# A change to a kernel

A Trainium2 kernel in Tile. Each change is traced through the code before it is run; then its result is given, and at the end why.

## The inputs

From the reference program:

~~~python
D_MODEL = 1024
BATCH = 1
SEQ = 512
DEPTH = 2
PLE_DIM = 256
HEAD_DIM = 64
SB_WIDTH = D_MODEL // 4
SB_HEADS = SB_WIDTH // HEAD_DIM
MLA_WIDTH = D_MODEL // 2
MLA_HEADS = MLA_WIDTH // HEAD_DIM
MLA_NOPE_DIM = 64
MLA_ROPE_DIM = 32
MLA_V_DIM = HEAD_DIM
MLA_Q_RANK = 384
MLA_KV_RANK = 256
CONV_WIDTH = D_MODEL // 4
CONV_K = 3
MIX_WIDTH = SB_WIDTH + MLA_WIDTH + CONV_WIDTH
IN_SIZES = (SB_WIDTH, SB_WIDTH, SB_WIDTH,
            MLA_Q_RANK, MLA_KV_RANK, MLA_ROPE_DIM,
            CONV_WIDTH, CONV_WIDTH, CONV_WIDTH)
IN_WIDTH = sum(IN_SIZES)
D_FF = 2816
Q_BLOCK = 128
ROPE_BASE = 10000.0
EPS = 1e-6
NEG_INF = -1e30
kernel_name = "hybrid_sb_mla_shortconv_macaron"
_drawn_inputs = setup_inputs
def setup_inputs(seed: int = 0) -> dict:
    key = jax.random.key(seed)
    ks = iter(jax.random.split(key, 32))
    def dense(shape, fan_in):
        return jax.random.normal(next(ks), shape, jnp.float32) * fan_in ** -0.5
    def gain(dim):
        return 1.0 + 0.05 * jax.random.normal(next(ks), (DEPTH, dim), jnp.float32)
    x = jax.random.normal(next(ks), (BATCH, SEQ, D_MODEL), jnp.float32)
    p = jax.random.normal(next(ks), (DEPTH, BATCH, SEQ, PLE_DIM), jnp.float32)
    offsets = jax.random.randint(next(ks), (BATCH, 1), 0, 1024, dtype=jnp.int32)
    positions = offsets + jnp.arange(SEQ, dtype=jnp.int32)[None, :]
    return {
        "x": x, "p": p, "positions": positions,
        "g_ffn1_pre": gain(D_MODEL),
        "w1_gate": dense((DEPTH, D_MODEL, D_FF), D_MODEL),
        "w1_up": dense((DEPTH, D_MODEL, D_FF), D_MODEL),
        "w1_down": dense((DEPTH, D_FF, D_MODEL), D_FF),
        "g_ffn1_post": gain(D_MODEL),
        "g_mix_pre": gain(D_MODEL),
        "w_in": dense((DEPTH, D_MODEL, IN_WIDTH), D_MODEL),
        "g_mla_q": gain(MLA_Q_RANK),
        "w_mla_uq": dense((DEPTH, MLA_Q_RANK, MLA_HEADS * (MLA_NOPE_DIM + MLA_ROPE_DIM)), MLA_Q_RANK),
        "g_mla_kv": gain(MLA_KV_RANK),
        "w_mla_ukv": dense((DEPTH, MLA_KV_RANK, MLA_HEADS * (MLA_NOPE_DIM + MLA_V_DIM)), MLA_KV_RANK),
        "w_conv": dense((DEPTH, CONV_K, CONV_WIDTH), CONV_K),
        "w_out": dense((DEPTH, MIX_WIDTH, D_MODEL), MIX_WIDTH),
        "g_mix_post": gain(D_MODEL),
        "g_ffn2_pre": gain(D_MODEL),
        "w2_gate": dense((DEPTH, D_MODEL, D_FF), D_MODEL),
        "w2_up": dense((DEPTH, D_MODEL, D_FF), D_MODEL),
        "w2_down": dense((DEPTH, D_FF, D_MODEL), D_FF),
        "g_ffn2_post": gain(D_MODEL),
        "g_ple_pre": gain(D_MODEL),
        "w_ple_gate": dense((DEPTH, D_MODEL, D_MODEL), D_MODEL),
        "w_ple_proj": dense((DEPTH, PLE_DIM, D_MODEL), PLE_DIM),
        "g_ple_post": gain(D_MODEL),
    }
def setup_inputs(seed=0):
    import zlib
    import numpy as np
    out = dict(_drawn_inputs(seed))
    spreads = {}
    factors = {'g_mla_q': 7.994, 'g_mla_kv': 5.278, 'g_ffn2_post': 2.95, 'g_ple_pre': 3.971}
    for name, (base, spread) in spreads.items():
        noise = np.random.default_rng([zlib.crc32(name.encode()), seed]).standard_normal(out[name].shape)
        drawn = base * np.exp(spread * noise) if base else spread * noise
        out[name] = __import__('jax').numpy.asarray(drawn.astype(out[name].dtype))
    for name, factor in factors.items():
        out[name] = (out[name] * factor).astype(out[name].dtype)
    return out
~~~

## The kernel

This version passes the check below. Lines that stand in the diff are not repeated here, as marked.

~~~python
import math
from contextlib import ExitStack
import numpy as np
import concourse.bass as bass
import concourse.tile as tile
from concourse import mybir
from concourse._compat import with_exitstack
F32 = mybir.dt.float32
F32R = mybir.dt.float32r
I32 = mybir.dt.int32
AF = mybir.ActivationFunctionType
ALU = mybir.AluOpType
PSUM = bass.MemoryType.PSUM
P = 128
S = 512
D = 1024
DEPTH = 2
NK = D // P
DFF = 2816
NF = DFF // P
TB = S // P
# ... lines 22 to 37 stand in the diff
    ("ffn1_pre", 8), ("ffn1_post", 8), ("mix_pre", 8), ("mix_post", 8),
    ("ffn2_pre", 8), ("ffn2_post", 8), ("ple_pre", 8), ("ple_post", 8),
    ("mla_q", 3), ("mla_kv", 2), ("conv", 6),
):
    G_COLS[_name] = _n
    _n += _w
G_N = _n
C_ID, C_MS, C_MM, C_TRI, C_ONE, C_COL = 0, 128, 256, 384, 512, 640
C_N = 644
_TWO_PI = 2 * math.pi
def _centered(v):
    return v - _TWO_PI * round(v / _TWO_PI)
def _constants():
    c = np.zeros((P, C_N), np.float32)
    i = np.arange(P)
    c[:, C_ID:C_ID + P] = np.eye(P)
    c[:, C_MS:C_MS + P] = np.where(i[:, None] >= i[None, :], NEG, 0.0)
    c[:, C_MM:C_MM + P] = np.where(i[None, :] > i[:, None], NEG, 0.0)
    c[:, C_TRI:C_TRI + P] = np.where(i[:, None] >= i[None, :], -1.0, 0.0)
    c[:, C_ONE:C_ONE + P] = -1.0
    c[:, C_COL] = (10000.0 ** (-(i % 16) / 16.0)).astype(np.float32)
    c[:, C_COL + 1] = np.where(i % 32 < 16, -1.0, 1.0)
    c[:, C_COL + 2] = math.pi / 2
    c[:, C_COL + 3] = 1.0
    return c
@with_exitstack
def hybrid_trunk(ctx: ExitStack, tc: tile.TileContext, a: dict, out: bass.AP):
    nc = tc.nc
    V, A, T, G = nc.vector, nc.scalar, nc.tensor, nc.gpsimd
    cst = ctx.enter_context(tc.tile_pool(name="cst", bufs=1))
    wp = ctx.enter_context(tc.tile_pool(name="wp", bufs=WBUFS))
    sp = ctx.enter_context(tc.tile_pool(name="sp", bufs=1))
    tp = ctx.enter_context(tc.tile_pool(name="tp", bufs=3))
    ps = ctx.enter_context(tc.tile_pool(name="ps", bufs=1, space=PSUM))
    def slot(dt=F32, name="s", tag="s"):
        return sp.tile([P, S], dt, tag=tag, name=name, bufs=SLOTS[tag])
    def aslot(dt=F32, name="a"):
        return slot(dt, name, "a")
    turn, dense = [0], [DENSE]
    def bank(name="ps", tag=None):
        if tag is None:
            tag = dense[0][turn[0] % len(dense[0])]
            turn[0] += 1
        return ps.tile([P, S], F32, tag=tag, name=name, bufs=BANKS[tag])
    def f(ap):
        return ap.bitcast(F32)
    def split(src, tag="s"):
        h, lo = slot(F32R, "h", tag), slot(F32R, "l", tag)
        A.copy(out=h, in_=src)
        V.tensor_tensor(out=lo, in0=src, in1=f(h), op=ALU.subtract)
        return h, lo
    x = [cst.tile([P, S], F32, name=f"x{k}") for k in range(NK)]
    for k in range(NK):
        nc.sync.dma_start(out=x[k], in_=a["x"][:, k, :])
    gains = cst.tile([P, DEPTH, G_N], F32, name="gains")
    nc.scalar.dma_start(out=gains, in_=a["small"])
    con = cst.tile([P, 4], F32, name="con")
    nc.scalar.dma_start(out=con, in_=a["const"][:, C_COL:C_COL + 4])
    ones_col = con[:, 3:4]
    ident = cst.tile([P, P], F32, name="ident")
    nc.scalar.dma_start(out=ident, in_=a["const"][:, C_ID:C_ID + P])
    tri = slot(name="tri")
    nc.scalar.dma_start(out=tri, in_=a["const"][:, C_MS:C_MS + 4 * P])
    conr = cst.tile([P, 5 * P], F32R, name="conr")
    A.copy(out=conr[:, 0:P], in_=ident)
    A.copy(out=conr[:, P:5 * P], in_=tri)
    ident_r = conr[:, C_ID:C_ID + P]
    masks_r = conr[:, C_MS:C_MS + P]
    maskm_r = conr[:, C_MM:C_MM + P]
    ntri_r = conr[:, C_TRI:C_TRI + P]
    nones_r = conr[:, C_ONE:C_ONE + P]
    half = cst.tile([P, DEPTH, 2, 8], F32, name="half")
    for l in range(DEPTH):
        for i, n in enumerate(("ffn1_post", "ffn2_post")):
            V.tensor_scalar(out=half[:, l, i, :], in0=gains[:, l, G_COLS[n]:G_COLS[n] + 8],
                            scalar1=0.5, scalar2=None, op0=ALU.mult)
# ... lines 114 to 162 stand in the diff
    class Squares:
        def __init__(self):
            self.acc, self.last, self.n = None, None, 0
        def add(self, src):
            sq = slot(name="sq")
            A.activation(out=sq, in_=src, func=AF.Square)
            if self.last is not None:
                if self.acc is None:
                    self.acc = self.last
                else:
                    G.tensor_tensor(out=self.acc, in0=self.acc, in1=self.last, op=ALU.add)
            self.last = sq
        def tiles(self):
            return [self.acc, self.last]
    def norm_in(l, name, update=None):
        hs, ls = [], []
        sq = Squares()
        if update is not None:
            update(0)
        for k in range(NK):
            g = gain(l, name, k)
            h, lo = slot(F32R, "xh"), slot(F32R, "xl")
            A.activation(out=h, in_=x[k], func=AF.Copy, scale=g)
            if update is not None and k + 1 < NK:
                update(k + 1)
            V.scalar_tensor_tensor(out=lo, in0=x[k], scalar=g, in1=f(h), op0=ALU.mult, op1=ALU.subtract)
            hs.append(h)
            ls.append(lo)
            sq.add(x[k])
        rt, rbp = rstd(sq.tiles(), D)
        rb = slot(name="rb")
        A.copy(out=rb, in_=rbp)
        return hs, ls, rt, rb
    def post(ys, sq, gcol, nxt):
        _, rbp = rstd(sq.tiles(), D)
        rb = slot(name="rbs")
        A.copy(out=rb, in_=rbp)
        def update(k):
            t = slot(name="t")
            if k % 2:
                G.tensor_tensor(out=t, in0=ys[k], in1=rb, op=ALU.mult)
            else:
                V.tensor_tensor(out=t, in0=ys[k], in1=rb if k else rbp, op=ALU.mult)
            V.scalar_tensor_tensor(out=x[k], in0=t, scalar=gcol(k), in1=x[k], op0=ALU.mult, op1=ALU.add)
            if nxt is None:
                nc.sync.dma_start(out=out[:, k, :], in_=x[k])
        if nxt is None:
            for k in range(NK):
                update(k)
            return None
        return norm_in(*nxt, update=update)
    def evac_y(m, o, sq):
        y = slot(name="y")
        sq.add(o)
        if m == NK - 1:
            A.copy(out=y, in_=o)
        else:
            V.tensor_copy(out=y, in_=o)
        return y
    def ffn(l, idx, state, nxt, before_post=None, early=None):
        xh, xl, rt, rb = state
        hid = []
        for m in range(NF):
            if m == 2 and early is not None:
# ... lines 227 to 250 stand in the diff
    def trig():
        posi = slot(I32, "posi")
        nc.scalar.dma_start(out=posi, in_=a["positions"].to_broadcast([P, S]))
        inv = con[:, 0:1]
        sign = con[:, 1:2]
        hpi = con[:, 2:3]
        M35, M23 = 1.5 * 2.0**35, 1.5 * 2.0**23
        c1 = round(_TWO_PI * 1024) / 1024
        c2 = _TWO_PI - c1
        t1, t0 = _centered(2.0**22), _centered(2.0**12)
        t1a, t0a = round(t1 * 1024) / 1024, round(t0 * 1024) / 1024
        def ts(o, i, s1, op0, s2=None, op1=ALU.bypass):
            V.tensor_scalar(out=o, in0=i, scalar1=s1, scalar2=s2, op0=op0, op1=op1)
        def fma(o, i, s, j):
            V.scalar_tensor_tensor(out=o, in0=i, scalar=s, in1=j, op0=ALU.mult, op1=ALU.add)
        ang, a1, a0, m1, m0, sm, n, r = (slot(name=q) for q in ("ang", "a1", "a0", "m1", "m0", "sm", "nn", "r"))
        V.tensor_copy(out=ang, in_=posi)
        ts(ang, ang, inv, ALU.mult)
        ts(a1, ang, M35, ALU.add, M35, ALU.subtract)
        V.tensor_tensor(out=a0, in0=ang, in1=a1, op=ALU.subtract)
        ts(m1, a1, 2.0**-22, ALU.mult, M23, ALU.add)
        ts(m1, m1, M23, ALU.subtract)
        ts(a1, a1, 2.0**-12, ALU.mult)
        fma(m0, m1, -1024.0, a1)
        ts(sm, m1, t1a, ALU.mult)
        fma(sm, m0, t0a, sm)
        V.tensor_tensor(out=n, in0=sm, in1=a0, op=ALU.add)
        ts(n, n, 1 / _TWO_PI, ALU.mult, M23, ALU.add)
        ts(n, n, M23, ALU.subtract)
        fma(r, n, -c1, sm)
        V.tensor_tensor(out=r, in0=r, in1=a0, op=ALU.add)
        fma(r, n, -c2, r)
        fma(r, m1, t1 - t1a, r)
        fma(r, m0, t0 - t0a, r)
        ts(n, r, 1 / _TWO_PI, ALU.mult, M23, ALU.add)
        ts(n, n, M23, ALU.subtract)
        fma(r, n, -c1, r)
        fma(r, n, -c2, r)
        lim = float(np.nextafter(np.float32(math.pi), np.float32(0)))
        ts(r, r, lim, ALU.min, -lim, ALU.max)
        A.activation(out=sin, in_=r, func=AF.Sin, scale=sign)
        V.scalar_tensor_tensor(out=r, in0=r, scalar=-1.0, in1=r, op0=ALU.mult, op1=ALU.max)
        A.activation(out=cos, in_=r, func=AF.Sin, scale=-1.0, bias=hpi)
    swap = [(i + 16) % 32 for i in range(32)]
    def sb_head(h, q, k, v, mix):
        pr, r0 = h // 2, 64 * (h % 2)
        rows = slice(r0, r0 + 64)
        qh, ql = q[pr]
        kh, kl = k[pr]
        vh, vl = v
        groups = (((1, 0), (3, 384)), ((2, 0),), ((0, 0),))
        widths = (512, 256, 512)
        where, zj = {}, {}
        sph, spl, wh, wl, z = [], [], [], [], []
        def scores(n):
            z.append(bank("z", "z"))
            for j, c0 in groups[n]:
                where[j] = (n, c0)
                zj[j] = z[n][:, c0:c0 + S - j * P]
                ks = slice(j * P, (j + 1) * P)
                qs = slice(j * P, S)
                T.matmul(zj[j][:, 0:P], ident_r, masks_r, start=c0 == 0, stop=False, skip_group_check=True)
                T.matmul(zj[j], kh[rows, ks], qh[rows, qs], start=False, stop=False, skip_group_check=True)
                T.matmul(zj[j], kh[rows, ks], ql[rows, qs], start=False, stop=False, skip_group_check=True)
                T.matmul(zj[j], kl[rows, ks], qh[rows, qs], start=False, stop=True, skip_group_check=True)
# ... lines 316 to 328 stand in the diff
            for j, _ in groups[n]:
                for j2 in range(j, TB):
                    b, c0 = where[j2]
                    w = S - j2 * P
                    lhs = ntri_r if j2 == j else nones_r
                    o = zj[j][:, (j2 - j) * P:]
                    for t in (sph, spl):
                        T.matmul(o, lhs, t[b][:, c0:c0 + w], start=False, stop=True, skip_group_check=True)
        def weights(n):
            w = widths[n]
            e, hh, ll = aslot(name="w"), aslot(F32R, "wh"), aslot(F32R, "wl")
            A.activation(out=e[:, :w], in_=z[n][:, :w], func=AF.Exp)
            A.copy(out=hh[:, :w], in_=e[:, :w])
            G.tensor_tensor(out=ll[:, :w], in0=e[:, :w], in1=f(hh[:, :w]), op=ALU.subtract)
            wh.append(hh)
            wl.append(ll)
        scores(0)
        scores(1)
        softplus(0)
        softplus(1)
        scores(2)
        after(0)
        after(1)
        softplus(2)
        weights(0)
        weights(1)
        after(2)
        weights(2)
        pv(wh, wl, where, vh, vl, pr, rows, mix)
    def pv(wh, wl, where, vh, vl, pr, rows, mix):
        o = bank("pv", "v")
        for j in range(TB):
            bnk, c0 = where[j]
            w = S - j * P
            vc = slice(pr * P, (pr + 1) * P)
            mm3(o[:, j * P:], vh[j][:, vc], vl[j][:, vc], wh[bnk][:, c0:c0 + w], wl[bnk][:, c0:c0 + w],
                j == 0, j == TB - 1)
        mh, ml = mix
        A.copy(out=mh[rows], in_=o[rows])
        V.tensor_tensor(out=ml[rows], in0=o[rows], in1=f(mh[rows]), op=ALU.subtract)
    MSCALE = 96.0**-0.5
    def mla_head(q, k, vh, vl, pr, rows, mix):
        qh, ql = q
        kh, kl = k
        groups = (((3, 0),), ((2, 0), (0, 384)), ((1, 0),))
        col = {3: 0, 2: 1, 0: 2, 1: 3}
# ... lines 375 to 380 stand in the diff
            cs = slice(c_0, c_0 + len(grp))
            for i, c0 in grp:
                w = (i + 1) * P
                o = s[:, c0:c0 + w]
                prob[i] = es[:, c0:c0 + w]
                t = slice(i * P, (i + 1) * P)
                T.matmul(o[:, w - P:], ident_r, maskm_r, start=c0 == 0, stop=False, skip_group_check=True)
                T.matmul(o, qh[0:96, t], kh[0:96, 0:w], start=False, stop=False, skip_group_check=True)
                T.matmul(o, qh[0:96, t], kl[0:96, 0:w], start=False, stop=False, skip_group_check=True)
                T.matmul(o, ql[0:96, t], kh[0:96, 0:w], start=False, stop=True, skip_group_check=True)
                V.tensor_reduce(out=mx[:, col[i]:col[i] + 1], in_=o, axis=mybir.AxisListType.X, op=ALU.max)
            V.tensor_scalar(out=mx[:, cs], in0=mx[:, cs], scalar1=-MSCALE, scalar2=None, op0=ALU.mult)
            for i, c0 in grp:
                c = col[i]
                A.activation(out=prob[i], in_=s[:, c0:c0 + (i + 1) * P], func=AF.Exp,
# ... lines 396 to 402 stand in the diff
        for n, grp in enumerate(tgroups):
            pt = bank("pt", "s")
            for j, c0 in grp:
# ... lines 406 to 412 stand in the diff
            V.tensor_tensor(out=ll[:, :w], in0=pt[:, :w], in1=f(hh[:, :w]), op=ALU.subtract)
            wh.append(hh)
            wl.append(ll)
        pv(wh, wl, where, vh, vl, pr, rows, mix)
    def mixer(l, state, nxt):
# ... lines 418 to 427 stand in the diff
            V.tensor_tensor(out=c, in0=o, in1=r, op=ALU.mult)
            return c
        def latent(ms, name):
            hs, sqs = [], []
            for j, m in enumerate(ms):
                c = scaled(in_tile(m), rb)
                g = gain(l, name, j)
                h, lo = slot(F32R, "ch"), slot(F32R, "cl")
                A.activation(out=h, in_=c, func=AF.Copy, scale=g)
                V.scalar_tensor_tensor(out=lo, in0=c, scalar=g, in1=f(h), op0=ALU.mult, op1=ALU.subtract)
                hs.append((h, lo))
                q = slot(name="sq")
                A.activation(out=q, in_=c, func=AF.Square)
# ... lines 441 to 465 stand in the diff
        vsh, vsl = ([slot(F32R, n).rearrange("p (b c) -> p b c", b=2) for _ in range(2)] for n in ("vsh", "vsl"))
        vh = [vsh[b // 2][:, b % 2] for b in range(TB)]
        vl = [vsl[b // 2][:, b % 2] for b in range(TB)]
        krt = tp.tile([P, TB, 32], F32, tag="krt", name="krt", bufs=1)
        for b in range(TB):
            o = vt[b]
            r = rt[:, b:b + 1]
            A.activation(out=vh[b], in_=o[:, 0:256], func=AF.Copy, scale=r)
# ... lines 474 to 496 stand in the diff
            u, y, b = slot(name="u"), slot(name="cy"), slot(name="cb")
            V.tensor_tensor(out=u, in0=in_tile(11 + j), in1=rb, op=ALU.mult)
            G.tensor_tensor(out=u, in0=u, in1=c, op=ALU.mult)
            V.tensor_scalar(out=y, in0=u, scalar1=gain(l, "conv", 3 * j + 2), scalar2=None, op0=ALU.mult)
            for i in (1, 0):
                n = 2 - i
                V.scalar_tensor_tensor(out=y[:, n:], in0=u[:, :S - n], scalar=gain(l, "conv", 3 * j + i),
                                       in1=y[:, n:], op0=ALU.mult, op1=ALU.add)
            V.tensor_tensor(out=b, in0=in_tile(13 + j), in1=rb, op=ALU.mult)
            G.tensor_tensor(out=y, in0=y, in1=b, op=ALU.mult)
# ... lines 507 to 513 stand in the diff
                ckv.extend(hs)
                norms["kt"], norms["k"] = latent_norm(sq, 256)
            else:
                hs, sq = latent((2, 3, 4), "mla_q")
                cq.extend(hs)
                _, norms["q"] = latent_norm(sq, 384)
        def values(_):
            wv = load_w(a["ukv_v"][l], 2, 512)
            for b in range(TB):
                o = bank("vm")
                vmh, vml = slot(F32R, "vmh"), slot(F32R, "vml")
# ... lines 525 to 533 stand in the diff
                vm.append((vmh, vml))
# ... lines 535 to 543 stand in the diff
            V.tensor_tensor(out=qs, in0=qs, in1=sin, op=ALU.mult)
            rope[g] = qr, qs
        heads = {}
        def project(pr):
# ... lines 548 to 595 stand in the diff
        for j in range(2):
            t = aslot(name="p")
            nc.sync.dma_start(out=t, in_=a["p"][l, :, j])
# ... lines 599 to 608 stand in the diff
        return proj
    def ple(l, state, proj, nxt):
# ... lines 611 to 620 stand in the diff
            V.tensor_tensor(out=y, in0=proj[m], in1=g1, op=ALU.mult)
            sq.add(y)
            ys.append(y)
        return post(ys, sq, lambda k: gain(l, "ple_post", k), nxt)
    cos = cst.tile([P, S], F32, name="cos")
    sin = cst.tile([P, S], F32, name="sin")
    state = norm_in(0, "ffn1_pre")
    for l in range(DEPTH):
        state, _ = ffn(l, 0, state, (l, "mix_pre"), early=None if l else trig)
        state = mixer(l, state, (l, "ffn2_pre"))
        state, proj = ffn(l, 1, state, (l, "ple_pre"), before_post=lambda: ple_proj(l))
        state = ple(l, state, proj, (l + 1, "ffn1_pre") if l + 1 < DEPTH else None)
def _tiles(w):
    l, kk, mm = w.shape
    return w.reshape(l, kk // P, P, mm // P, P).transpose(0, 3, 2, 1, 4)
def _layout(i):
    L = DEPTH
    a = {}
    a["x"] = i["x"][0].T.reshape(NK, P, S).transpose(1, 0, 2)
    a["p"] = i["p"][:, 0].transpose(0, 2, 1).reshape(L, 2, P, S).transpose(0, 2, 1, 3)
    a["positions"] = i["positions"]
    for n in (1, 2):
        a[f"w{n}_gu"] = np.stack([_tiles(i[f"w{n}_gate"]), _tiles(i[f"w{n}_up"])], axis=2)
        a[f"w{n}_down"] = _tiles(i[f"w{n}_down"])
    w = i["w_in"]
    a["win_f"] = _tiles(np.concatenate(
        [w[:, :, 1152:1408], w[:, :, 768:1152], w[:, :, 0:512], w[:, :, 1696:2208], w[:, :, 1440:1696]], axis=2))
# ... lines 648 to 661 stand in the diff
    a["const"] = _constants()
    return {k: np.ascontiguousarray(v) for k, v in a.items()}
def kernel(**inputs):
    import concourse.bacc as bacc
    from concourse.bass_utils import run_bass_kernel_spmd
    arrays = _layout({k: np.asarray(v) for k, v in inputs.items()})
    nc = bacc.Bacc("TRN2", target_bir_lowering=False, num_devices=1)
    aps = {
        k: nc.dram_tensor(f"in_{k}", v.shape, mybir.dt.from_np(v.dtype), kind="ExternalInput").ap()
        for k, v in arrays.items()
    }
    out = nc.dram_tensor("out", (P, NK, S), F32, kind="ExternalOutput").ap()
    with tile.TileContext(nc) as tc:
        hybrid_trunk(tc, aps, out)
    r = run_bass_kernel_spmd(nc, [{f"in_{k}": v for k, v in arrays.items()}], core_ids=[0])
    y = r.results[0]["out"]
    return np.ascontiguousarray(y.transpose(1, 0, 2).reshape(D, S).T)[None]
~~~

## The check

Each version is built for the chip and then run in the instruction-level simulator with its race detector on. The run must end, and the outputs must be finite and agree with the reference within bounds. A version can fail by a data race, a semaphore race, a deadlock, NaN or inf, wrong values, a read of memory that it has not written, or a refusal by the build. The simulator fills memory that was never written with NaN and refuses most reads of bytes that still belong to an earlier tile. Tile gives a tile its slot at its first write; tiles of one tag take their slots in the order in which the code first writes them, while other ready work may be reordered; a deadlock over slots is found when the kernel is built.

## Change 1, to the kernel above

~~~diff
--- before.py
+++ after.py
@@ -22,16 +22,16 @@
 EPS = 1e-6
 NEG = -(2.0**100)
 HEADS = 8
-WBUFS, RAWBUFS = 3, 2
-SLOTS = {"a": 24, "s": 51}
-WMAX = 1024
-HID_A = 9
-BANKS = {"z": 3, "s": 2, "v": 1, "d": 2}
-DENSE = "zsdzsdzv"
-DENSE_MIX = "sd"
-KEY_TILES = 3
-MIX_ORDER = "s0 s1 s2 s3 lk lq v0 r0 p0 m0 m1 c0 p1 m2 m3 c1 r1 p2 m4 m5 p3 m6 m7"
-DOWN_CHUNKS = ((0, 8), (8, 15), (15, 22))
+WBUFS, RAWBUFS = 6, 2
+SLOTS = {"a": 22, "m": 16, "s": 37}
+HID_TAGS = "m" * 8 + "a" * 8 + "s" * 6
+BANKS = {"z": 3, "s": 2, "v": 1, "d": 1, "f": 1}
+DENSE = "zsdzfsz"
+DENSE_MIX = "sdsf"
+KEY_TILES = 4
+MIX_ORDER = "s0 s1 s2 s3 c0 c1 lk lq k0 r0 p0 v0 p1 m0 f0 m1 f1 r1 p2 m2 f2 m3 f3 p3 m4 f4 m5 f5 m6 f6 m7 f7"
+DOWN_CHUNKS = ((0, 8), (8, 16), (16, 22))
+OUT_ORDER = (0, 1, 6, 7, 2, 3, 4, 5)
 G_COLS = {}
 _n = 0
 for _name, _w in (
@@ -114,49 +114,52 @@
     def gain(l, name, k):
         c = G_COLS[name] + k
         return gains[:, l, c:c + 1]
-    def load_w(src, *dims):
-        n = math.prod(dims)
-        assert n <= WMAX
-        raw = wp.tile([P, n], F32, tag="raw", name="raw", padded_shape=[P, WMAX], bufs=RAWBUFS)
+    def load_w(src, slabs, cols):
+        assert slabs * cols <= 2 * S
+        def tile_(dt, tag, n, width, **kw):
+            t = wp.tile([P, n * cols], dt, tag=tag, name=tag, padded_shape=[P, width], **kw)
+            return t.rearrange("p (a b) -> p a b", a=n)
+        raw = tile_(F32, "raw", slabs, 2 * S, bufs=RAWBUFS)
         nc.sync.dma_start(out=raw, in_=src)
-        h = wp.tile([P, n], F32R, tag="wh", name="wh", padded_shape=[P, WMAX])
-        lo = wp.tile([P, n], F32R, tag="wl", name="wl", padded_shape=[P, WMAX])
-        A.copy(out=h, in_=raw)
-        V.tensor_tensor(out=lo, in0=raw, in1=f(h), op=ALU.subtract)
-        if len(dims) == 2:
-            r = lambda t: t.rearrange("p (a b) -> p a b", a=dims[0])
-        else:
-            r = lambda t: t.rearrange("p (a b c) -> p a b c", a=dims[0], b=dims[1])
-        return r(h), r(lo)
+        per = S // cols
+        out = []
+        for k0 in range(0, slabs, per):
+            n = min(per, slabs - k0)
+            h, lo = tile_(F32R, "wh", n, S), tile_(F32R, "wl", n, S)
+            A.copy(out=h, in_=raw[:, k0:k0 + n])
+            V.tensor_tensor(out=lo, in0=raw[:, k0:k0 + n], in1=f(h), op=ALU.subtract)
+            out += [(h[:, k], lo[:, k]) for k in range(n)]
+        return out
     def mm3(o, wh, wl, xh, xl, start, stop):
         T.matmul(o, wh, xh, start=start, stop=False)
         T.matmul(o, wh, xl, start=False, stop=False)
         T.matmul(o, wl, xh, start=False, stop=stop)
     def rsqrt_cols(o, v4, inv_d):
-        c = 0.703952253
+        c0, c1 = 0.703952253, 2.38924456
+        a = 0.375 * c0**5
+        lam = a**-2
         t = lambda n, dt=F32: tp.tile([P, TB], dt, tag=n, name=n)
-        v, ti, y0, q, w, y1 = t("r_v"), t("r_t", I32), t("r_y0", I32), t("r_q"), t("r_w"), t("r_y1")
-        V.tensor_scalar(out=v, in0=v4, scalar1=inv_d, scalar2=EPS, op0=ALU.mult, op1=ALU.add)
-        V.tensor_scalar(out=ti, in0=v.bitcast(I32), scalar1=1, scalar2=None, op0=ALU.logical_shift_right)
-        V.tensor_scalar(out=y0, in0=ti, scalar1=-1.0, scalar2=float(0x5F1FFFF9), op0=ALU.mult, op1=ALU.add)
+        v, y0, q, z, w = t("r_v"), t("r_y0", I32), t("r_q"), t("r_z"), t("r_w")
+        V.tensor_scalar(out=v, in0=v4, scalar1=inv_d * lam, scalar2=EPS * lam, op0=ALU.mult, op1=ALU.add)
+        V.tensor_scalar(out=y0, in0=v.bitcast(I32), scalar1=-0.5, scalar2=float(0x5F1FFFF9 - 2**31),
+                        op0=ALU.mult, op1=ALU.add)
         y = f(y0)
-        V.tensor_tensor(out=q, in0=y, in1=y, op=ALU.mult)
-        V.tensor_tensor(out=q, in0=q, in1=v, op=ALU.mult)
-        V.scalar_tensor_tensor(out=y1, in0=q, scalar=2.38924456, in1=y, op0=ALU.subtract, op1=ALU.mult)
-        V.tensor_tensor(out=q, in0=y1, in1=y1, op=ALU.mult)
-        V.scalar_tensor_tensor(out=q, in0=q, scalar=c * c, in1=v, op0=ALU.mult, op1=ALU.mult)
-        V.tensor_scalar(out=w, in0=q, scalar1=-0.375 * c, scalar2=1.25 * c, op0=ALU.mult, op1=ALU.add)
-        V.tensor_tensor(out=w, in0=w, in1=q, op=ALU.mult)
-        V.scalar_tensor_tensor(out=o, in0=w, scalar=-1.875 * c, in1=y1, op0=ALU.add, op1=ALU.mult)
-    def rstd(sqs, dim):
-        st = bank("st", "d")[:, 0:TB]
+        V.tensor_tensor(out=q, in0=v, in1=y, op=ALU.mult)
+        V.tensor_tensor(out=q, in0=q, in1=y, op=ALU.mult)
+        V.scalar_tensor_tensor(out=z, in0=q, scalar=c1, in1=y, op0=ALU.subtract, op1=ALU.mult)
+        V.tensor_tensor(out=q, in0=v, in1=z, op=ALU.mult)
+        V.tensor_tensor(out=q, in0=q, in1=z, op=ALU.mult)
+        V.scalar_tensor_tensor(out=w, in0=q, scalar=-1.25 / (0.375 * c0**2), in1=q, op0=ALU.add, op1=ALU.mult)
+        V.scalar_tensor_tensor(out=o, in0=w, scalar=1.875 / (0.375 * c0**4), in1=z, op0=ALU.add, op1=ALU.mult)
+    def rstd(sqs, dim, tag="v"):
+        st = bank("st", tag)[:, 0:TB]
         for i, sq in enumerate(sqs):
             for b in range(TB):
                 T.matmul(st[:, b:b + 1], sq[:, b * P:(b + 1) * P], ones_col,
                          start=(i == 0 and b == 0), stop=(i == len(sqs) - 1), skip_group_check=True)
         rt = tp.tile([P, TB], F32, tag="rt", name="rt", bufs=4)
         rsqrt_cols(rt, st, 1.0 / dim)
-        rb = bank("rb", "d")
+        rb = bank("rb", tag)
         for b in range(TB):
             T.transpose(rb[:, b * P:(b + 1) * P], rt[:, b:b + 1].to_broadcast([P, P]), ident)
         return rt, rb
@@ -227,24 +230,24 @@
                 early()
             o = []
             for j in range(2):
-                wh, wl = load_w(a[f"w{idx + 1}_gu"][l, m, j], NK, P)
+                w = load_w(a[f"w{idx + 1}_gu"][l, m, j], NK, P)
                 b = bank()
                 for k in range(NK):
-                    mm3(b, wh[:, k], wl[:, k], xh[k], xl[k], k == 0, k == NK - 1)
+                    mm3(b, *w[k], xh[k], xl[k], k == 0, k == NK - 1)
                 o.append(b)
             g1, u1 = slot(name="g1"), slot(name="u1")
             V.tensor_tensor(out=g1, in0=o[0], in1=rb, op=ALU.mult)
             A.activation(out=g1, in_=g1, func=AF.Silu)
             V.tensor_tensor(out=u1, in0=o[1], in1=rb, op=ALU.mult)
             V.tensor_tensor(out=u1, in0=g1, in1=u1, op=ALU.mult)
-            hid.append(split(u1, "a" if m < HID_A else "s"))
+            hid.append(split(u1, HID_TAGS[m]))
         sq, ys = Squares(), []
         for m in range(NK):
             o = bank()
             for k0, k1 in DOWN_CHUNKS:
-                wh, wl = load_w(a[f"w{idx + 1}_down"][l, m, :, k0:k1, :], k1 - k0, P)
+                w = load_w(a[f"w{idx + 1}_down"][l, m, :, k0:k1, :], k1 - k0, P)
                 for k in range(k0, k1):
-                    mm3(o, wh[:, k - k0], wl[:, k - k0], *hid[k], k == 0, k == NF - 1)
+                    mm3(o, *w[k - k0], *hid[k], k == 0, k == NF - 1)
             ys.append(evac_y(m, o, sq))
         extra = before_post() if before_post else None
         return post(ys, sq, lambda k: half[:, l, idx, k:k + 1], nxt), extra
@@ -316,13 +319,14 @@
         def softplus(n):
             w = widths[n]
             e, s_, hh, ll = aslot(name="e"), aslot(name="s_"), aslot(F32R, "sph"), aslot(F32R, "spl")
-            A.activation(out=e[:, :w], in_=z[n][:, :w], func=AF.Abs)
+            V.tensor_scalar(out=e[:, :w].bitcast(I32), in0=z[n][:, :w].bitcast(I32), scalar1=0x7FFFFFFF,
+                            scalar2=None, op0=ALU.bitwise_and)
             A.activation(out=e[:, :w], in_=e[:, :w], func=AF.Exp, scale=-1.0)
             A.activation(out=e[:, :w], in_=e[:, :w], func=AF.Ln, bias=ones_col)
             V.scalar_tensor_tensor(out=s_[:, :w], in0=z[n][:, :w], scalar=0.0, in1=e[:, :w],
                                    op0=ALU.max, op1=ALU.add)
-            A.copy(out=hh[:, :w], in_=s_[:, :w])
-            G.tensor_tensor(out=ll[:, :w], in0=s_[:, :w], in1=f(hh[:, :w]), op=ALU.subtract)
+            V.tensor_copy(out=hh[:, :w], in_=s_[:, :w])
+            V.tensor_tensor(out=ll[:, :w], in0=s_[:, :w], in1=f(hh[:, :w]), op=ALU.subtract)
             sph.append(hh)
             spl.append(ll)
         def after(n):
@@ -375,6 +379,7 @@
         mx = tp.tile([P, TB], F32, tag="mx", name="mx")
         sm = tp.tile([P, TB], F32, tag="sm", name="sm")
         prob = {}
+        dg = aslot(name="dg").rearrange("p (b c) -> p b c", b=TB)
         for grp in groups:
             s, es = bank("s", "z"), aslot(name="es")
             c_0 = col[grp[0][0]]
@@ -396,7 +401,7 @@
                              bias=mx[:, c:c + 1], scale=MSCALE, accum_out=sm[:, c:c + 1])
             V.reciprocal(out=sm[:, cs], in_=sm[:, cs])
             for i, _ in grp:
-                V.tensor_scalar(out=prob[i], in0=prob[i], scalar1=sm[:, col[i]:col[i] + 1], scalar2=None,
+                V.tensor_scalar(out=dg[:, i], in0=ident, scalar1=sm[:, col[i]:col[i] + 1], scalar2=None,
                                 op0=ALU.mult)
         tgroups = (((2, 0),), ((3, 0), (1, 128)), ((0, 0),))
         where, wh, wl = {}, [], []
@@ -406,7 +411,7 @@
                 where[j] = (n, c0)
                 for i in range(j, TB):
                     o = c0 + (i - j) * P
-                    T.transpose(pt[:, o:o + P], prob[i][:, j * P:(j + 1) * P], ident)
+                    T.matmul(pt[:, o:o + P], prob[i][:, j * P:(j + 1) * P], dg[:, i], start=True, stop=True)
             w = c0 + S - j * P
             hh, ll = aslot(F32R, "pth"), aslot(F32R, "ptl")
             A.copy(out=hh[:, :w], in_=pt[:, :w])
@@ -418,10 +423,10 @@
         xh, xl, rt, rb = state
         dense[0] = DENSE_MIX
         def in_tile(m, tag=None):
-            wh, wl = load_w(a["win_f"][l, m], NK, P)
+            w = load_w(a["win_f"][l, m], NK, P)
             o = bank("in", tag)
             for k in range(NK):
-                mm3(o, wh[:, k], wl[:, k], xh[k], xl[k], k == 0, k == NK - 1)
+                mm3(o, *w[k], xh[k], xl[k], k == 0, k == NK - 1)
             return o
         def scaled(o, r, name="c"):
             c = slot(name=name)
@@ -441,25 +446,25 @@
                 sqs.append(q)
             return hs, sqs
         def latent_norm(sqs, dim):
-            r_t, r_p = rstd(sqs, dim)
+            r_t, r_p = rstd(sqs, dim, "d")
             r_b = slot(name="rb")
             A.copy(out=r_b, in_=r_p)
             return r_t, r_b
         q = []
         for m in (5, 6):
-            o = in_tile(m)
+            o = in_tile(m, "z")
             c = slot(name="c")
             V.scalar_tensor_tensor(out=c, in0=o, scalar=0.125, in1=rb, op0=ALU.mult, op1=ALU.mult)
-            q.append(split(c))
-        kk = [split(scaled(in_tile(m), rb)) for m in (7, 8)]
+            q.append(split(c, "m"))
+        kk = [split(scaled(in_tile(m, t), rb), "m") for m, t in ((7, "z"), (8, "v"))]
         vt = [bank("vt") for _ in range(TB)]
         for k0, k1 in ((0, 3), (3, 6), (6, 8)):
-            wh, wl = load_w(a["win_t"][l, :, k0:k1, :], k1 - k0, 288)
+            w = load_w(a["win_t"][l, :, k0:k1, :], k1 - k0, 288)
             for b in range(TB):
                 ob = vt[b][:, 0:288]
                 ts_ = slice(b * P, (b + 1) * P)
                 for k in range(k0, k1):
-                    wh_, wl_ = wh[:, k - k0], wl[:, k - k0]
+                    wh_, wl_ = w[k - k0]
                     T.matmul(ob, xh[k][:, ts_], wh_, start=(k == 0), stop=False)
                     T.matmul(ob, xh[k][:, ts_], wl_, start=False, stop=False)
                     T.matmul(ob, xl[k][:, ts_], wh_, start=False, stop=(k == NK - 1))
@@ -474,23 +479,10 @@
             V.scalar_tensor_tensor(out=vl[b], in0=o[:, 0:256], scalar=r, in1=f(vh[b]),
                                    op0=ALU.mult, op1=ALU.subtract)
             V.tensor_scalar(out=krt[:, b], in0=o[:, 256:288], scalar1=r, scalar2=None, op0=ALU.mult)
-        o = bank("krp")
-        for b in range(TB):
-            T.transpose(o[0:32, b * P:(b + 1) * P], krt[:, b], ident)
-        kr, krs = slot(name="kr"), slot(name="krs")
-        A.copy(out=kr[0:32], in_=o[0:32])
-        V.stream_shuffle(out=krs[0:32], in_=kr[0:32], mask=swap)
-        V.tensor_tensor(out=kr[0:32], in0=kr[0:32], in1=cos[0:32], op=ALU.mult)
-        V.tensor_tensor(out=krs[0:32], in0=krs[0:32], in1=sin[0:32], op=ALU.mult)
-        V.tensor_tensor(out=kr[0:32], in0=kr[0:32], in1=krs[0:32], op=ALU.add)
-        keys = [(aslot(F32R, "kh"), aslot(F32R, "kl")) for _ in range(KEY_TILES)]
-        for kh, kl in keys:
-            A.copy(out=kh[64:96], in_=kr[0:32])
-            V.tensor_tensor(out=kl[64:96], in0=kr[0:32], in1=f(kh[64:96]), op=ALU.subtract)
         halves = {}
         def mix(k):
             if k not in halves:
-                halves[k] = slot(F32R, "mh"), slot(F32R, "ml")
+                halves[k] = slot(F32R, "mh", "m"), slot(F32R, "ml", "m")
             return halves[k]
         def conv(j):
             c = scaled(in_tile(9 + j), rb)
@@ -507,7 +499,21 @@
             mh, ml = mix(6 + j)
             A.copy(out=mh, in_=y)
             G.tensor_tensor(out=ml, in0=y, in1=f(mh), op=ALU.subtract)
-        ckv, cq, vm, norms = [], [], [], {}
+        ckv, cq, vm, keys, norms = [], [], [], [], {}
+        def rotary_key(_):
+            o = bank("krp")
+            for b in range(TB):
+                T.transpose(o[0:32, b * P:(b + 1) * P], krt[:, b], ident)
+            kr, krs = slot(name="kr"), slot(name="krs")
+            A.copy(out=kr[0:32], in_=o[0:32])
+            V.stream_shuffle(out=krs[0:32], in_=kr[0:32], mask=swap)
+            V.tensor_tensor(out=kr[0:32], in0=kr[0:32], in1=cos[0:32], op=ALU.mult)
+            V.tensor_tensor(out=krs[0:32], in0=krs[0:32], in1=sin[0:32], op=ALU.mult)
+            V.tensor_tensor(out=kr[0:32], in0=kr[0:32], in1=krs[0:32], op=ALU.add)
+            keys[:] = [(aslot(F32R, "kh"), aslot(F32R, "kl")) for _ in range(KEY_TILES)]
+            for kh, kl in keys:
+                A.copy(out=kh[64:96], in_=kr[0:32])
+                V.tensor_tensor(out=kl[64:96], in0=kr[0:32], in1=f(kh[64:96]), op=ALU.subtract)
         def latents(n):
             if n == "k":
                 hs, sq = latent((0, 1), "mla_kv")
@@ -525,9 +531,9 @@
                 ts_ = slice(b * P, (b + 1) * P)
                 for k in range(2):
                     h, lo = ckv[k]
-                    T.matmul(o, h[:, ts_], wv[0][:, k], start=(k == 0), stop=False)
-                    T.matmul(o, h[:, ts_], wv[1][:, k], start=False, stop=False)
-                    T.matmul(o, lo[:, ts_], wv[0][:, k], start=False, stop=(k == 1))
+                    T.matmul(o, h[:, ts_], wv[k][0], start=(k == 0), stop=False)
+                    T.matmul(o, h[:, ts_], wv[k][1], start=False, stop=False)
+                    T.matmul(o, lo[:, ts_], wv[k][0], start=False, stop=(k == 1))
                 r = norms["kt"][:, b:b + 1]
                 A.activation(out=vmh, in_=o, func=AF.Copy, scale=r)
                 V.scalar_tensor_tensor(out=vml, in0=o, scalar=r, in1=f(vmh), op0=ALU.mult, op1=ALU.subtract)
@@ -535,9 +541,9 @@
         rope = {}
         def rotary(g):
             uqw = load_w(a["uq_r"][l, :, g], 3, P)
-            o = bank("qr")
+            o = bank("qr", "d")
             for k in range(3):
-                mm3(o, uqw[0][:, k], uqw[1][:, k], *cq[k], k == 0, k == 2)
+                mm3(o, *uqw[k], *cq[k], k == 0, k == 2)
             qr, qs = scaled(o, norms["q"], "qr"), slot(name="qs")
             V.stream_shuffle(out=qs, in_=qr, mask=swap)
             V.tensor_tensor(out=qr, in0=qr, in1=cos, op=ALU.mult)
@@ -548,48 +554,62 @@
             g, p2 = int(pr) // 2, int(pr) % 2
             rq_b, rkv_b = norms["q"], norms["k"]
             qr, qs = rope[g]
-            uqn = load_w(a["uq_n"][l, :, pr], 3, P)
-            qo = bank("qo")
+            w = load_w(a["pair"][l, pr], 5, P)
+            qo = bank("qo", "d")
             for k in range(3):
-                mm3(qo, uqn[0][:, k], uqn[1][:, k], *cq[k], k == 0, k == 2)
-            uk = load_w(a["ukv_k"][l, :, pr], 2, P)
-            ko = bank("ko")
-            for k in range(2):
-                mm3(ko, uk[0][:, k], uk[1][:, k], *ckv[k], k == 0, k == 1)
+                mm3(qo, *w[k], *cq[k], k == 0, k == 2)
+            qs_ = []
             for j in range(2):
                 rows = slice(64 * j, 64 * j + 64)
-                i = 2 * p2 + j
-                r32 = slice(32 * i, 32 * i + 32)
-                qf, kf = aslot(name="qf"), aslot(name="kf")
+                r32 = slice(32 * (2 * p2 + j), 32 * (2 * p2 + j) + 32)
+                qf, qh, ql = slot(name="qf"), slot(F32R, "qh"), slot(F32R, "ql")
                 V.tensor_tensor(out=qf[0:64], in0=qo[rows], in1=rq_b[rows], op=ALU.mult)
                 G.tensor_tensor(out=qf[64:96], in0=qr[r32], in1=qs[r32], op=ALU.add)
+                A.copy(out=qh[0:96], in_=qf[0:96])
+                G.tensor_tensor(out=ql[0:96], in0=qf[0:96], in1=f(qh[0:96]), op=ALU.subtract)
+                qs_.append((qh, ql))
+            ko = bank("ko", "d")
+            for k in range(2):
+                mm3(ko, *w[3 + k], *ckv[k], k == 0, k == 1)
+            for j in range(2):
+                rows = slice(64 * j, 64 * j + 64)
+                kf = slot(name="kf")
                 V.tensor_tensor(out=kf[0:64], in0=ko[rows], in1=rkv_b[rows], op=ALU.mult)
-                qh, ql = aslot(F32R, "qh"), aslot(F32R, "ql")
-                A.copy(out=qh[0:96], in_=qf[0:96])
-                V.tensor_tensor(out=ql[0:96], in0=qf[0:96], in1=f(qh[0:96]), op=ALU.subtract)
                 kh, kl = keys[(2 * pr + j) % KEY_TILES]
                 A.copy(out=kh[0:64], in_=kf[0:64])
-                V.tensor_tensor(out=kl[0:64], in0=kf[0:64], in1=f(kh[0:64]), op=ALU.subtract)
-                heads[2 * pr + j] = (qh, ql), (kh, kl)
+                G.tensor_tensor(out=kl[0:64], in0=kf[0:64], in1=f(kh[0:64]), op=ALU.subtract)
+                heads[2 * pr + j] = qs_[j], (kh, kl)
         def mla(h):
             pr, j = h // 2, h % 2
             mla_head(*heads[h], *zip(*vm), pr, slice(64 * j, 64 * j + 64), mix(2 + pr))
         def sb(h):
             sb_head(h, q, kk, (vh, vl), mix(h // 2))
+        part = {}
+        def out_first(m):
+            if m % 2 == 0:
+                part["w"] = load_w(a["wo_a"][l, m // 2], 8, P)
+            o = bank("wo", "f")
+            for k in range(4):
+                mm3(o, *part["w"][m % 2 * 4 + k], *mix(OUT_ORDER[k]), k == 0, k == 3)
+            part[m] = slot(name="part")
+            A.copy(out=part[m], in_=o)
         table = tc.keep_in_program_order(A.preload_act_table_set("natural_log_exp_and_others"))
         with tc.issue_after(table.ins):
             for step in MIX_ORDER.split():
-                fn = dict(s=sb, m=mla, p=project, r=rotary, c=conv, l=latents, v=values)[step[0]]
+                fn = dict(s=sb, m=mla, f=out_first, p=project, r=rotary, c=conv, l=latents, v=values, k=rotary_key)[step[0]]
                 fn(int(step[1]) if step[1].isdigit() else step[1])
         sq, ys = Squares(), []
         dense[0] = DENSE
         for m in range(NK):
+            if m % 2 == 0:
+                w = load_w(a["wo_b"][l, m // 2], 8, P)
             o = bank("wo")
-            wh, wl = load_w(a["w_out"][l, m], NK, P)
-            order = (0, 1, 6, 7, 2, 3, 4, 5)
-            for k in order:
-                mm3(o, wh[:, k], wl[:, k], *mix(k), k == order[0], k == order[-1])
-            ys.append(evac_y(m, o, sq))
+            for k in range(4, 8):
+                mm3(o, *w[m % 2 * 4 + k - 4], *mix(OUT_ORDER[k]), k == 4, k == 7)
+            y = slot(name="y")
+            V.tensor_tensor(out=y, in0=o, in1=part[m], op=ALU.add)
+            sq.add(y)
+            ys.append(y)
         return post(ys, sq, lambda k: gain(l, "mix_post", k), nxt)
     def ple_proj(l):
         pin, proj = [], []
@@ -599,10 +619,10 @@
             pin.append(split(t, "a"))
         for m in range(NK):
             if m % 4 == 0:
-                pw = load_w(a["ple_proj"][l, :, m:m + 4], 4, 2, P)
+                pw = load_w(a["ple_proj"][l, m // 4], 8, P)
             o = bank()
             for k in range(2):
-                mm3(o, pw[0][:, m % 4, k], pw[1][:, m % 4, k], *pin[k], k == 0, k == 1)
+                mm3(o, *pw[m % 4 * 2 + k], *pin[k], k == 0, k == 1)
             t = aslot(name="pp")
             A.copy(out=t, in_=o)
             proj.append(t)
@@ -611,10 +631,10 @@
         xh, xl, rt, rb = state
         sq, ys = Squares(), []
         for m in range(NK):
-            wh, wl = load_w(a["ple_gate"][l, m], NK, P)
+            w = load_w(a["ple_gate"][l, m], NK, P)
             og = bank()
             for k in range(NK):
-                mm3(og, wh[:, k], wl[:, k], xh[k], xl[k], k == 0, k == NK - 1)
+                mm3(og, *w[k], xh[k], xl[k], k == 0, k == NK - 1)
             g1, y = slot(name="g1"), slot(name="y")
             V.tensor_tensor(out=g1, in0=og, in1=rb, op=ALU.mult)
             A.activation(out=g1, in_=g1, func=AF.Sigmoid)
@@ -648,14 +668,17 @@
     t = np.concatenate([w[:, :, 512:768], w[:, :, 1408:1440]], axis=2)
     a["win_t"] = t.reshape(L, NK, P, 288).transpose(0, 2, 1, 3)
     uq = i["w_mla_uq"].reshape(L, 3, P, HEADS, 96)
-    a["uq_n"] = uq[..., :64].reshape(L, 3, P, 4, P).transpose(0, 2, 3, 1, 4)
+    uq_n = uq[..., :64].reshape(L, 3, P, 4, P).transpose(0, 3, 2, 1, 4)
     a["uq_r"] = uq[..., 64:].reshape(L, 3, P, 2, P).transpose(0, 2, 3, 1, 4)
     ukv = i["w_mla_ukv"].reshape(L, 2, P, HEADS, P)
-    a["ukv_k"] = ukv[..., :64].reshape(L, 2, P, 4, P).transpose(0, 2, 3, 1, 4)
+    ukv_k = ukv[..., :64].reshape(L, 2, P, 4, P).transpose(0, 3, 2, 1, 4)
+    a["pair"] = np.concatenate([uq_n, ukv_k], axis=3)
     a["ukv_v"] = ukv[..., 64:].reshape(L, 2, P, 512).transpose(0, 2, 1, 3)
-    a["w_out"] = _tiles(i["w_out"])
+    wo = _tiles(i["w_out"]).reshape(L, 4, 2, P, NK, P).transpose(0, 1, 3, 2, 4, 5)
+    for n, ks in (("wo_a", OUT_ORDER[:4]), ("wo_b", OUT_ORDER[4:])):
+        a[n] = wo[:, :, :, :, list(ks)].reshape(L, 4, P, 8, P)
     a["ple_gate"] = _tiles(i["w_ple_gate"])
-    a["ple_proj"] = _tiles(i["w_ple_proj"]).transpose(0, 2, 1, 3, 4)
+    a["ple_proj"] = _tiles(i["w_ple_proj"]).reshape(L, 2, 4, P, 2, P).transpose(0, 1, 3, 2, 4, 5).reshape(L, 2, P, 8, P)
     cols = [i["g_" + n].reshape(L, -1, P).transpose(2, 0, 1) for n in list(G_COLS)[:-1]]
     cv = i["w_conv"].reshape(L, 3, 2, P).transpose(3, 0, 2, 1).reshape(P, L, 6)
     a["small"] = np.concatenate(cols + [cv], axis=2)
~~~

### Trace

1. The hunks, in order.
- Constants: `WBUFS` 6; tags a 22, m 16, s 37; banks z3 s2 v1 d1 f1; `KEY_TILES` 4; new `MIX_ORDER`, `OUT_ORDER`, chunks.
- `load_w`: half-width `wh`/`wl` tiles, a list of pairs.
- `rsqrt_cols`: new seed, rescaled v. `rstd` takes a tag, default "v".
- `ffn`: list indexing, `HID_TAGS`.
- `softplus`: Abs becomes a VectorE `bitwise_and`; the split moves to VectorE.
- `mla_head`: tile `dg`; transposes become matmuls with `dg`.
- `mixer`: q, kk, mix tiles on "m"; new bank tags; `rotary_key` step; `project` reordered; `out_first`; second out-projection pass.
- `ple_proj`, `ple`, `_layout`: indexing, arrays `pair`, `wo_a`, `wo_b`.

2. Space. Slots 22+16+37 = 75, as 24+51. Weights: 6 × 2 KiB × 2 tags = 24 KiB, as 3 × 4 KiB × 2. Banks 3+2+1+1+1 = 8. No growth.

3. `load_w`. For (8,128): per = 4, two pairs. For (3,288): per = 1, three pairs, 864 ≤ 1024. For (2,512): per = 1, two pairs. For (5,128): 4+1. At most three `wh` per load against 6 bufs. `out_first` takes two at f0 and holds one of them to f1, with only m1 between, which loads nothing. No weight-slot cycle.

4. `rsqrt_cols`. Does the seed come out negative as the algebra needs? y0 = −0.5·bits(v) + (0x5F1FFFF9 − 2^31). With M − bits/2 = k in (0, 2^31), the int32 value k − 2^31 has pattern 0x80000000 + k, so y = −y_seed. For v4/d = 1: c0^5 = 0.17287, a = 0.064826, lam ≈ 238. bits ≈ 0x436E0000, half 0x21B70000, k ≈ 0x3D68FFF9 ≈ 0.0569, against 238^-0.5 = 0.0648. q = v·y² = 0.770. z = (0.770 − 2.389)(−0.0569) = +0.0921, so c0·z ≈ 0.0648 = v^-1/2. With Q = c0²·v·z²: o = z(0.375Q² − 1.25Q + 1.875)/(0.375 c0^4) = v^-1/2/(0.375 c0^5) = v^-1/2/a. Since v = lam·u and lam^-1/2 = a, o = u^-1/2. The value −1.117e9 fits int32; fp32 rounding of 128 in the pattern is far below the seed error. The formula holds.

5. `softplus`. In and out are both I32 views, immediate 0x7FFFFFFF. The Trainium skill, "DVE: scalar operands, raw-bit mode, write accounting and state across instructions", states that in raw-bit mode AND is exact and the immediate is a raw pattern. One PSUM input, SBUF output: legal. `V.tensor_copy` into F32R `hh` is followed by `ll = s_ − f(hh)`, so hh+ll = s_ whatever the rounding.

6. `dg`. `dg[:, i]` = ident × 1/sum per query partition, written for i = 3, 2, 0, 1 before the matmuls. out[key, n] = Σ_q prob[q,key]·dg[q,n] = prob[n,key]/sum[n]: the normalised transpose. Every matmul has start and stop into its own 128 columns and nothing accumulates; the Trainium skill, "PSUM — Partial Sum Buffer", says first_mm clears bits, not data, so earlier blocks survive. Tag a at an MLA head: 8 keys, dg, 3 es, 6 pth/ptl = 18 ≤ 22.

7. Banks at mixer start. q uses z, z; kk uses z, v; explicit tags leave `turn` alone. `vt` takes four turns of "sdsf": two s, one d, one f in any rotation, exactly the bufs. All four are drained by `vh`, `vl`, `krt` writes. `latent_norm` on "d": `st` is released after the first `tensor_scalar`, `rb` follows. `qo` then `ko` on "d": `qo` is read only by the `qf` writes, which need s slots.

8. Tag m (16). q and kk: 8. mix0, mix1: 12. q[0], kk[0] free after s1, the rest after s3. c0, c1: mix6, mix7; then mix2..5. Final set 8 pairs = 16, all read before `post`. In `ffn` hid 0–7 take 16 m, 8–15 take 16 a, 16–21 take 12 s. `ple_proj` adds pin 4 + p + 8 pp on a after hid readers. Fits.

9. Tag s (37) in `ffn`: xh/xl 16, rb 1, hid 12, g1, u1: 31. In the down pass xh is free; ys 8, hid 12, squares 3. `trig` at m = 2: 17 + 9 + 2. Fits.

10. Tag s in `mixer`, step by step. Start: 16 + rb = 17, vsh/vsl 4 = 21 until s3. c0/c1: 17 + c, u, y, b. lk: ckv 4, sq, norm rb → 22. lq: cq 6 while xh lives until in_tile(4): 16+1+5+6+c+3 sq = 32. After lq, xh/xl and rb are free (conv ran earlier). Base: ckv 4, cq 6, two norms = 12. k0: kr, krs transient. r0: qr, qs → 14. p0: qh/ql 4 → 18. v0: 8 → 26. p1: 4 → 30 plus qf/kf transient; qr/qs g0 free → 28. m0, f0, m1, f1: −4 +2 → 26. r1: 28. p2: 32 plus transient. m2 f2 m3 f3: 30. p3: 30 plus one `qf` at most until the `qo` matmuls free cq, then 28 plus transient qf; then ckv, norms, rope free. Peak about 35–36 ≤ 37.

11. Keys. `keys[(2*pr+j) % 4]`: p0 → 0,1; p1 → 2,3; p2 → 0,1 after m0, m1; p3 → 2,3 after m2, m3. Each overwrite follows its last reader in code. Rows 64:96 are written in k0 before p0. `G.tensor_tensor` operands `qf`, `qh`, `kf`, `kh` are SBUF, both from partition 0.

12. `out_first`. Which mix tiles does it read? `OUT_ORDER[:4]` = 0, 1, 6, 7: written in s0–s3, c0, c1, all before f0. The second pass reads 2..5 after m7. Layout: `wo` is (L, m//2, P, m%2, k, P); four k chosen → index m%2·4 + k, matching `part["w"][m % 2 * 4 + k]` and `w[m % 2 * 4 + k - 4]`. Bank f: `A.copy` to `part[m]` frees it; later "sdsf" users after f0 do not exist, `pt` is on s.

13. Other layouts. `pair`: (L,4,P,3,P) and (L,4,P,2,P) joined on axis 3; `w[3 + k]` is the key slab. `ple_proj`: (L,2,P,4,2,P) → index m%4·2 + k. `uq_r[l,:,g]` is (P,3,P). DMA sources now match the 3-D `raw` view; (8,16),(16,22) give 8 and 6 slabs.

14. `rstd` on "v" (one bank) in `post`: `rbp` is read by `A.copy` and by update(0), both before `norm_in` allocates its `st`; update(0) needs one s slot, available. Pv bank and kk's "v" are free by then. `y = o + part[m]` has one PSUM input.

15. Weighing. No certain fault appears. The riskiest new accesses are the s count at p2, closed by step 10's count with one or two slots spare, and the I32 `bitwise_and` on PSUM, closed by matching I32 views. The version is expected to pass.

Verdict before the run: it passes the check (chance of passing: 66 in 100).

### Result

The version passed the check.

## Why change 1 passed

A near version deadlocked:

~~~text
DeadlockException: Deadlock detected!
Tile s_4509 (needed by I-4511, InstMatmult from kernel.py::392) is waiting for a slot of tag 'z' of pool 'ps' (bufs=3); all of that tag's slots are held by s_4401, s_4412, s_4430.
Tile wh_4483 (needed by I-4485, InstTensorCopy from kernel.py::129) is waiting for a slot of tag 'wh' (without tag= or offset=, a tile's tag is its name) of pool 'wp' (bufs=6); all of that tag's slots are held by wh_4246, wh_4250, wh_4295, wh_4299, wh_4349, wh_4353.
[cut]
~~~

From that version to this one:

~~~diff
--- before.py
+++ after.py
@@ -559,4 +559,14 @@
             for k in range(3):
                 mm3(qo, *w[k], *cq[k], k == 0, k == 2)
+            qs_ = []
+            for j in range(2):
+                rows = slice(64 * j, 64 * j + 64)
+                r32 = slice(32 * (2 * p2 + j), 32 * (2 * p2 + j) + 32)
+                qf, qh, ql = slot(name="qf"), slot(F32R, "qh"), slot(F32R, "ql")
+                V.tensor_tensor(out=qf[0:64], in0=qo[rows], in1=rq_b[rows], op=ALU.mult)
+                G.tensor_tensor(out=qf[64:96], in0=qr[r32], in1=qs[r32], op=ALU.add)
+                A.copy(out=qh[0:96], in_=qf[0:96])
+                G.tensor_tensor(out=ql[0:96], in0=qf[0:96], in1=f(qh[0:96]), op=ALU.subtract)
+                qs_.append((qh, ql))
             ko = bank("ko", "d")
             for k in range(2):
@@ -564,17 +574,10 @@
             for j in range(2):
                 rows = slice(64 * j, 64 * j + 64)
-                i = 2 * p2 + j
-                r32 = slice(32 * i, 32 * i + 32)
-                qf, kf = slot(name="qf"), slot(name="kf")
-                V.tensor_tensor(out=qf[0:64], in0=qo[rows], in1=rq_b[rows], op=ALU.mult)
-                G.tensor_tensor(out=qf[64:96], in0=qr[r32], in1=qs[r32], op=ALU.add)
+                kf = slot(name="kf")
                 V.tensor_tensor(out=kf[0:64], in0=ko[rows], in1=rkv_b[rows], op=ALU.mult)
-                qh, ql = slot(F32R, "qh"), slot(F32R, "ql")
-                A.copy(out=qh[0:96], in_=qf[0:96])
-                G.tensor_tensor(out=ql[0:96], in0=qf[0:96], in1=f(qh[0:96]), op=ALU.subtract)
                 kh, kl = keys[(2 * pr + j) % KEY_TILES]
                 A.copy(out=kh[0:64], in_=kf[0:64])
                 G.tensor_tensor(out=kl[0:64], in0=kf[0:64], in1=f(kh[0:64]), op=ALU.subtract)
-                heads[2 * pr + j] = (qh, ql), (kh, kl)
+                heads[2 * pr + j] = qs_[j], (kh, kl)
         def mla(h):
             pr, j = h // 2, h % 2
~~~

The weakest place is `project`. The change cuts tag d from 2 banks to 1 and puts both `qo = bank("qo", "d")` and `ko = bank("ko", "d")` on it. The deciding rule is Tile's slot rule, stated with the check and applied to the code: `ko` gets the slot only after every reader of `qo` has run.

In this version the first `for j in range(2)` loop issues both `V.tensor_tensor(out=qf[0:64], in0=qo[rows], ...)` before `ko` is created. Neither read depends on `ko`, so the bank frees.

The near version reads `qo` and `ko` in one loop, all on tag s: trip 0 writes `qf` and `kf`, trip 1 writes its `qf`. Tiles of one tag are first written in code order, so `kf` of trip 0 precedes `qf` of trip 1. `kf` needs `ko`, `ko` needs the d bank, and the d bank needs the `qf` write of trip 1: a cycle. The original kernel also read both in one loop, but there `qo` and `ko` came from `DENSE_MIX = "sd"`, on two different tags with two banks each.

The printed message shows only waits on tags 'z' and 'wh' and is cut. These are likely stalls behind the cycle; the message does not name the pair. The chip was not run.

The trace in hindsight. Step 7 decided it: `qo` "is read only by the `qf` writes", though it did not note that both precede `ko` and `kf` in code.

False steps:
- Step 9, "xh/xl 16, rb 1, hid 12, g1, u1: 31": the last hid pair is written after the last `xh` reader, so at most 10 hid tiles on s live beside xh/xl.
- Step 10, "cq 6 while xh lives until in_tile(4)": the third pair comes from that tile, so only 4 coexist with `xh`.

Both overcount; the finding stands. Step 10's v0 count of 8 follows the printed `vmh, vml` lines. The pass settles, for build and simulator, the s count at p2 and the `bitwise_and` on PSUM.

To carry over. When a change cuts a PSUM tag to one bank and puts two tiles on it in turn, check that every reader of the first tile is written before anything that depends on the second, including the first-write order of the tag those readers write into.
